# A change to a kernel

A Trainium2 kernel in raw Bass. Each change is traced through the code before it is run; then its result is given, and at the end why.

## The inputs

From the reference program:

~~~python
D_MODEL = 1024
BATCH = 1
SEQ = 256
DEPTH = 4
N_MIXERS = 3
N_A = (DEPTH + 2) // 3
N_B = (DEPTH + 1) // 3
N_C = DEPTH // 3
EPS = 1e-6
GM_CHUNK = 128
GM_GROUPS = 8
GM_INNER = 2 * D_MODEL
GM_GROUP_DIM = GM_INNER // GM_GROUPS
MLA_HEADS = 8
MLA_Q_RANK = D_MODEL // 4
MLA_KV_RANK = D_MODEL // 8
MLA_NOPE = 128
MLA_ROPE = 64
MLA_V = 128
ROPE_THETA = 10000.0
ATTN_BLOCK = 128
HG_HEADS = 8
HG_DK = 128
HG_DV = D_MODEL // HG_HEADS
HG_CHUNK = 64
FF_DIM = 2816
CONV_W = 3
DEPTH_2 = 2
D_MIX = D_MODEL
GROUP_DIM = 64
W_A = D_MIX // 4
W_SSD = D_MIX // 2
W_CONF = D_MIX - W_A - W_SSD
A_CONV = 3
SSD_HEAD_DIM = 64
SSD_HEADS = W_SSD // SSD_HEAD_DIM
SSD_GROUPS = 2
SSD_STATE = 128
SSD_CONV = 4
SSD_CHUNK = 128
SSD_XBC = W_SSD + 2 * SSD_GROUPS * SSD_STATE
CONF_KERNEL = 31
IN_COLS = 3 * W_A + W_SSD + SSD_XBC + SSD_HEADS + 2 * W_CONF
D_FF = ((8 * D_MODEL // 3 + 127) // 128) * 128
N_EXPERTS = 8
TOP_K = 2
D_FF_EXPERT = 7 * D_MODEL // 2
MOE_BLOCK = 128
EPS_2 = 1e-5
def setup_inputs(seed=0):
    out = dict(first_inputs(seed))
    for name, value in second_inputs(seed + 1).items():
        if name != "x":
            out[name + "_2"] = value
    return out
def setup_inputs(seed=0):
    import zlib
    import numpy as np
    out = dict(_drawn_inputs(seed))
    spreads = {}
    factors = {'conf_ln_g_2': 3.507,
     'conf_ln_b_2': 4.223,
     'norm_final_2': 8.125,
     'mla_q_norm_g': 3.006,
     'ssd_norm_w_2': 3.172,
     'norm_ffn_2': 2.934}
    for name, (base, spread) in spreads.items():
        noise = np.random.default_rng([zlib.crc32(name.encode()), seed]).standard_normal(out[name].shape)
        drawn = base * np.exp(spread * noise) if base else spread * noise
        out[name] = __import__('jax').numpy.asarray(drawn.astype(out[name].dtype))
    for name, factor in factors.items():
        out[name] = (out[name] * factor).astype(out[name].dtype)
    return out
~~~

## The kernel

This version passes the check below. Parts that the changes do not touch are left out, as marked.

~~~python
from contextlib import ExitStack
import concourse.bass as bass
from concourse import mybir
import numpy as np
F32 = mybir.dt.float32
I32 = mybir.dt.int32
ALU = mybir.AluOpType
ACT = mybir.ActivationFunctionType
AX_X = mybir.AxisListType.X
P = 128
TOK = 256
D = 1024
# ... lines 13 to 15 left out
FF = 2816
KF = FF // P
GM_INNER, GM_GROUPS = 2048, 8
# ... lines 19 to 40 left out
UP_SLOTS, DOWN_SLOTS = 14, 7
SLOTS = UP_SLOTS + DOWN_SLOTS
SLOT = 4096
BUFFERS = 7
SIDE = {
# ... lines 46 to 50 left out
LAST_BATCH = len(BATCHES) - 1
LEVELS = [128, 64, 32, 16, 8, 4, 2, 1]
NEG = -1e30
RING = 4
SLAB_TILES = 16
ADA_TILES = 6 * D // P
ADA_FIRST = 16
ADA_RING = 4
ADA_DEEP = 16
FIRST_PARTS = [(0, 2), (2, 4), (4, 6), (6, 7), (7, 8)]
SLABS = {
# ... lines 62 to 68 stand in the diff
    for group in GROUPS:
        for c in range(len(UP_CHUNKS)):
            for r in group:
                if r:
                    yield r, c
                elif c + 1 < len(UP_CHUNKS):
# ... lines 75 to 79 left out
class ExpertCounts:
    def __init__(self):
        self.slot, self.made, self.parts, self.bank_made, self.needs, self.number = {}, {}, {}, {}, {}, {}
        slot = made = parts = 0
        bank, held, n = {}, {}, 0
        for step in [None] + list(expert_order()) + ["end"]:
# ... lines 86 to 96 left out
            jobs = {None: [("gather", 0)], "end": [("scatter", LAST_BATCH)]}.get(step) or SIDE.get(step, [])
            for kind, which in jobs:
                banks = {"gather": [6, 7][:(units_of(which) + 1) // 2], "flip": [6], "scatter": [7, 6, 7, 6]}[kind]
# ... lines 100 to 104 left out
        self.slots, self.units, self.part_count, self.side = slot, made, parts, n
def program_order(stages):
    out = []
    for kind, i in stages:
        if kind == "gmlp":
            out += [("gm_in", i // 3), ("gm_out", i // 3)]
        elif kind == "mla":
            out += [("mla_a", 0), ("mla_qb", 0), ("mla_kvb", 0), ("mla_o", 0)]
        elif kind == "hgrn":
            out += [("hg_in", 0), ("hg_o", 0)]
        elif kind == "ffn":
            out += [("ff_up", i), ("ff_down", i)]
# ... lines 117 to 123 stand in the diff
STAGES = [("ada", 0), ("gmlp", 0), ("ffn", 0), ("mla", 1), ("ffn", 1), ("hgrn", 2), ("ffn", 2),
          ("gmlp", 3), ("ffn", 3), ("final_1", 0),
          ("hybrid", 0), ("swiglu", 0), ("hybrid", 1), ("moe", 1), ("final_2", 0)]
def column_layout():
    at, n = {}, 0
    for name, cols in [
        ("ada_b", DEPTH * 48), ("mix_g", DEPTH * KD), ("ffn_g", DEPTH * KD),
        ("gm_ln_g", 2 * KG), ("gm_ln_b", 2 * KG), ("q_norm", 2), ("kv_norm", 1), ("hg_lb", DEPTH * KD),
        ("hg_norm", 1), ("ff_conv", DEPTH * KF * 8), ("final_g", KD), ("norm_mix_2", 2 * KD),
# ... lines 133 to 136 left out
    ]:
        at[name] = n
        n += cols
    return at, n
COL, NCOL = column_layout()
CONST = {"ident": 0, "ones": P, "mean": 3 * P, "tri": 4 * P, "mask": 5 * P, "neg": 13 * P, "sel": 14 * P,
         "iota": 22 * P, "prior": 23 * P, "expert": 23 * P + 8, "base": 23 * P + 16,
         "nth": 23 * P + 16 + len(MORE), "fold": 23 * P + 16 + 2 * len(MORE),
         "first": 24 * P + 16 + 2 * len(MORE)}
# ... lines 146 to 151 stand in the diff
        self.seen = {}
        self.made = 0
    def tick(self):
        self.made += 1
        return self.sem
    def own(self, eng):
        eng.wait_ge(self.sem, self.made)
    def wait(self, eng, n=1):
        self.seen[eng] = self.seen.get(eng, 0) + n
        eng.wait_ge(self.sem, self.seen[eng])
    def now(self, eng):
        return self.seen.get(eng, 0)
    def skip(self, eng, n):
        self.seen[eng] = self.seen.get(eng, 0) + n
def build(nc, ins, out, stages=STAGES):
    order = program_order(stages)
    first_slab, n = {}, 0
    for sec in order:
        first_slab[sec] = n
        n += SLABS[sec[0]][0]
    with ExitStack() as ctx:
        def sb(name, shape, dt=F32):
            return ctx.enter_context(nc.sbuf_tensor(name, shape, dt))
        def sem(name):
            return ctx.enter_context(nc.semaphore(name))
        ring = sb("ring", [P, RING, SLAB_TILES * P])
        X = sb("X", [P, KD, TOK])
        HT = sb("HT", [P, 2 * KD, TOK])
        H, T = HT[:, 0:KD, :], HT[:, KD:2 * KD, :]
        C = sb("C", [P, 4, 2, TOK])
        A = sb("A", [P, 32, TOK])
        B = sb("B", [P, 64, TOK])
        R = sb("R", [P, TOK])
        S = sb("S", [P, 2, TOK])
        dg = sb("dg", [P, 2, P])
        UW = sb("UW", [P, KD * (TOK + 4) + 2 * GM_GROUPS * P])
# ... lines 188 to 203 left out
        ps = [ctx.enter_context(nc.psum_tensor(f"ps{i}", [P, 512], F32)) for i in range(8)]
# ... lines 205 to 215 left out
        w_ready = [sem(f"w_ready{b}") for b in range(RING)]
# ... lines 217 to 229 left out
        slab_done = sem("slab_done")
        pe_done = Count(sem("pe_done"))
        free_act = sem("free_act")
        free_dve = sem("free_dve")
# ... lines 234 to 253 left out
        silu_done = Count(sem("silu_done"))
# ... lines 255 to 265 left out
        prob_made = Count(sem("prob_made"))
        prob_turned = Count(sem("prob_turned"))
        prob_copied = Count(sem("prob_copied"))
        head_made = Count(sem("head_made"))
# ... lines 270 to 275 stand in the diff
        moe_ready = [sem(f"moe_ready{b}") for b in range(BUFFERS)]
        moe_used = sem("moe_used")
        up_done = sem("up_done")
        gate_done = sem("gate_done")
# ... lines 280 to 340 left out
        place = B[:, 20, :].rearrange("p (t c) -> p t c", t=2)
        gplace = [B[:, 21, :].rearrange("p (t c) -> p t c", t=2), dtw[:, :].rearrange("p (t c) -> p t c", t=2)]
        gplace_t = [B[:, 22, :], R[:, :]]
        y_slot = [B[:, 24:28, :].rearrange("p a c -> p (a c)"), cact[:, :]]
# ... lines 345 to 356 stand in the diff
        tokens_of = [2, 0, 1, 2, 0, 1, 2, 1]
        y_bank = [3, 4, 4, 3, 4, 4, 3]
        y_bank_free = [0, 0, 2, 1, 3, 5, 4]
        spare = [B[:, 4:8, :].rearrange("p a c -> p (a c)"), B[:, 28:32, :].rearrange("p a c -> p (a c)"),
# ... lines 361 to 364 left out
        batch_of = {r: b for b, rounds in enumerate(BATCHES) for r in rounds}
# ... lines 366 to 372 left out
        def parts_before(r, c):
            if isinstance(r, int):
                return counts.parts[r, c]
# ... lines 376 to 384 left out
            return spot[:, f * UNIT:(f + n) * UNIT]
        squares_c = C[:, :, :, :].rearrange("p a b t -> p (a b) t")
        h_total = KD * sum(kind not in ("ada", "final_1", "moe") for kind, _ in stages)
        block = ctx.enter_context(nc.Block())
# ... lines 389 to 395 stand in the diff
            before[sec] = dict(total)
            if sec[0] == "hy_in":
                total["dve"] += 7
                total["act"] += 3
# ... lines 400 to 404 left out
            banks, who = bank_uses(sec[0])
            total[who] += banks
        before["moe"] = total
        slabs_before_moe = n
        @block.sync
        def _(sp):
            sp.dma_start(cact[:, :], ins["c_rows"]).then_inc(c_ready, 16)
            sp.dma_start(X[:, :, :], ins["x"]).then_inc(in_ready, 16)
            sp.dma_start(vec[:, 0:VEC_FIRST], ins["vectors"][:, 0:VEC_FIRST]).then_inc(vec_ready, 16)
            sp.dma_start(con[:, 0:CONST_FIRST], ins["constants"][:, 0:CONST_FIRST]).then_inc(con_ready, 16)
            first_pairs = ins["w_ada"][0:ADA_FIRST].rearrange("(q k) p c -> k p q c", q=2)
            parts = 0
            for k in range(KD):
                sp.dma_start(B[:, 8 * k:8 * k + 8, :].rearrange("p (q a) t -> p q (a t)", q=2), first_pairs[k])\
                  .then_inc(ada_first[k], 16)
                lo, hi = FIRST_PARTS[parts]
                if hi == k + 1:
                    sp.dma_start(ring[:, :, lo * 256:hi * 256],
                                 ins["w_gm_in"][0:RING, :, lo * 256:hi * 256].rearrange("s p c -> p s c"))\
                      .then_inc(w_first[parts], 16)
                    parts += 1
            for name, use in order:
                n, tiles = SLABS[name]
                g0 = first_slab[(name, use)]
                src = ins["w_" + name]
                s = 0
                if name == "hy_in":
                    sp.wait_ge(slab_done, g0 - RING)
                    sp.dma_start(dtw[:, :], ins["w_dt"][use]).then_inc(dt_ready, 16)
                if (name, use) == ("gm_in", 1):
                    sp.dma_start(wsbs[:, :], ins["spatial"][:, 1, :]).then_inc(spatial_ready, 16)
                if g0 == 0:
                    sp.dma_start(flat_c, src[RING]).then_inc(w_ready[0], 16)
                    for b in range(1, RING):
                        sp.wait_ge(slab_done, b + 1)
                        sp.dma_start(ring[:, b, 0:tiles * P], src[RING + b]).then_inc(w_ready[b], 16)
                    sp.dma_start(wsbs[:, :], ins["spatial"][:, 0, :]).then_inc(spatial_ready, 16)
                    sp.dma_start(vec[:, VEC_FIRST:NCOL], ins["vectors"][:, VEC_FIRST:NCOL]).then_inc(vec_rest, 16)
                    s = 2 * RING
                rounds = (n - s) // RING
                if rounds > 1:
                    with sp.Fori(0, rounds) as i:
                        for b in range(RING):
                            g = g0 + s + b
                            sp.wait_ge(slab_done, i * RING + (g - RING + 1))
                            sp.dma_start(ring[:, g % RING, 0:tiles * P],
                                         src[i * RING + (use * n + s + b)]).then_inc(w_ready[g % RING], 16)
                    s += rounds * RING
                if g0 == 0:
                    sp.dma_start(con[:, CONST_FIRST:NCONST], ins["constants"][:, CONST_FIRST:NCONST]).then_inc(con_rest, 16)
                    sp.dma_start(posi[:, :], ins["positions"]).then_inc(positions_ready, 16)
                for t in range(s, n):
                    g = g0 + t
# ... lines 458 to 465 stand in the diff
                for j in range(count):
                    n = first + j
                    b = (at + j) % BUFFERS if isinstance(r, int) else n % BUFFERS
                    if not isinstance(r, int) or at + j >= BUFFERS:
                        sp.wait_ge(moe_used, at + (j - BUFFERS + 1))
# ... lines 471 to 477 stand in the diff
                        sp.wait_ge(u_turned, 2)
                    src = ins["w_moe_up"][e * UP_SLOTS + n] if n < UP_SLOTS else \
                        ins["w_moe_down"][e * DOWN_SLOTS + (n - UP_SLOTS)]
                    sp.dma_start(slot_of[b], src).then_inc(moe_ready[b], 16)
            chosen = {0: 0}
            for r, c in expert_order():
                if r not in chosen:
                    sp.wait_ge(plan_ready, 1)
                    for q in next(group for group in GROUPS if r in group):
                        if q:
                            chosen[q] = sp.value_load(plan_i[0:1, TURN[q]:TURN[q] + 1], min_val=0, max_val=EXPERTS - 1)
                slots(r, c, chosen[r])
            sp.wait_ge(plan_ready, 2)
            end = sp.value_load(plan_i[0:1, ENTRIES:ENTRIES + 1], min_val=EXPERTS, max_val=ENTRIES)
# ... lines 492 to 495 left out
            h_ready.wait(sp, h_total - KD)
            for m in range(4):
                h_ready.wait(sp, 2)
                sp.dma_start(out[:, 2 * m:2 * m + 2, :], H[:, 2 * m:2 * m + 2, :]).then_inc(out_done, 16)
            sp.wait_ge(out_done, 64)
        @block.gpsimd
        def _(pool):
            pool.wait_ge(slab_done, RING)
# ... lines 504 to 508 left out
            for i in range(DEPTH - 1):
                pool.wait_ge(slab_done, first_slab[("ff_up", i)])
# ... lines 511 to 518 left out
        def _(pe):
            mm = nc.tensor.matmul
            def slab_wait(g, r=0):
                pe.wait_ge(w_ready[g % RING], r * 16 + 16 * (g // RING))
            def banks_back(sec):
                pe.wait_ge(free_act, before[sec]["act"])
                pe.wait_ge(free_dve, before[sec]["dve"])
            def bank_wait(sec, m, r=0):
                _, who = bank_uses(sec[0])
                pe.wait_ge({"act": free_act, "dve": free_dve}[who], r + (before[sec][who] + m - 3))
# ... lines 529 to 542 left out
            def first_product(sec, shifted, sums):
                g0 = first_slab[sec]
                n = TOK + 1 if shifted else TOK
                slab_wait(g0)
                for j in range(2):
                    bank = ps[5 * j]
# ... lines 549 to 561 left out
            def gemm(sec, slabs=None, behind=lambda: None):
                g0 = first_slab[sec]
                count = slabs or SLABS[sec[0]][0]
                for t in range(1, min(4, count)):
                    slab_wait(g0 + t)
# ... lines 567 to 573 left out
                if rounds > 1:
                    with pe.Fori(0, rounds) as i:
                        for b in range(4):
                            slab_wait(g0 + s + b, i)
                            bank_wait(sec, s + b, i * 4)
                            pair(ps[b], (g0 + s + b) % RING, H).then_inc(slab_done, 1)
                    s += rounds * 4
                for t in range(s, count):
                    slab_wait(g0 + t)
                    bank_wait(sec, t)
                    pair(ps[t % 4], (g0 + t) % RING, H).then_inc(slab_done, 1)
            def gemm_deep(sec, src, kt, per_tile, tile_wait):
                g0 = first_slab[sec]
                per_slab = kt // per_tile
                s = 0
                for m in range(4):
                    if m >= 2:
                        pe.wait_ge(free_dve, before[sec]["dve"] + m - 1)
                    for j in range(2):
                        bank = ps[7][:, 0:TOK] if m == 3 and j else ps[4 + m % 2][:, j * TOK:(j + 1) * TOK]
                        for part in range(per_tile):
                            g = g0 + s
                            slab_wait(g)
                            for k in range(per_slab):
                                kk = part * per_slab + k
                                if m == 0 and j == 0:
                                    tile_wait(kk)
                                last = mm(bank, ring[:, g % RING, k * P:(k + 1) * P], src[:, kk, :],
# ... lines 602 to 607 stand in the diff
                    slab_wait(g0 + m)
                    if tile_wait is None and m == 0:
                        banks_back(sec)
                    elif tile_wait is not None:
                        pe.wait_ge(free_act, before[sec]["act"] - 3 + m)
                    for j in range(2):
                        bank = ps[7][:, 0:TOK] if m == 3 and j else ps[m][:, j * TOK:(j + 1) * TOK]
                        for k in range(KD):
                            if tile_wait is not None and m == 0 and j == 0:
                                tile_wait(k)
                            last = mm(bank, ring[:, (g0 + m) % RING, k * 256 + j * P:k * 256 + j * P + P],
                                      src[:, k, :], start=(k == 0), stop=(k == KD - 1))
# ... lines 620 to 626 left out
            def token_sums(col, tiles, wait=lambda n: None, bank=6):
# ... lines 628 to 644 left out
            def summed(bank=6):
                token_sums(0, [S[:, 0, :]], lambda n: sq_ready.wait(pe), bank).then_inc(stat_done.sem, 1)
# ... lines 647 to 661 left out
            def two_norms():
                def sums():
# ... lines 664 to 666 left out
            def gmlp(i):
# ... lines 668 to 684 left out
                for m in range(1 if i else RING, GM_GROUPS + 1):
                    slab = flat_c if (i, m) == (0, RING) else ring[:, (g0 + m) % RING, :]
                    slab_wait(g0 + m)
# ... lines 688 to 700 left out
                for m in range(GM_GROUPS + 1, 2 * GM_GROUPS):
                    slab_wait(g0 + m)
                    bank_wait(sec, m)
                    pair(ps[m % 4], (g0 + m) % RING, H).then_inc(slab_done, 1)
# ... lines 705 to 720 left out
                gemm_deep(("gm_out", j), A, KG, 1, product_wait)
            def ffn(i):
                gemm(("ff_up", i))
                gemm_deep(("ff_down", i), A, KF, 2, lambda k: g_ready.wait(pe))
# ... lines 725 to 731 stand in the diff
                    slab_wait(g0 + t)
                    bank_wait(sec, t)
                    for j in range(3 - t):
                        for k in range(KD):
# ... lines 736 to 738 left out
                            last = mm(ps[t][:, j * TOK:(j + 1) * TOK], ring[:, (g0 + t) % RING, o:o + P], H[:, k, :],
                                      start=(k == 0), stop=(k == KD - 1))
                    last.then_inc(slab_done, 1)
                sec = ("mla_qb", 0)
                pe.wait_ge(free_act, before[("mla_a", 0)]["act"] + 1)
                for s in range(2):
                    g = first_slab[sec] + s
                    slab_wait(g)
# ... lines 747 to 765 left out
                slab_wait(g)
                for b in range(4):
                    pe.wait_ge(free_act, before[("mla_qb", 0)]["act"] + 5 + b)
# ... lines 769 to 773 left out
                for b in range(4):
                    if b == 3:
                        pe.wait_ge(free_dve, before[sec]["dve"] + 1)
# ... lines 777 to 803 left out
                pe.wait_ge(free_act, before[("mla_o", 0)]["act"] - 4)
                pe.wait_ge(free_dve, before[("mla_kvb", 0)]["dve"] + 4)
                for h in range(3):
                    scores(h)
                pe.wait_ge(free_act, before[("mla_o", 0)]["act"])
# ... lines 809 to 816 left out
            def hgrn(i):
# ... lines 818 to 820 left out
                def half(m, j):
                    if j == 0:
                        slab_wait(g0 + m)
# ... lines 824 to 833 left out
                def products(n):
                    if n < 0:
                        pe.wait_ge(free_act, before[sec]["act"] + 8)
# ... lines 837 to 880 left out
            def hybrid(i):
                sec, g0 = ("hy_in", i), first_slab[("hy_in", i)]
                a0, d0 = before[sec]["act"], before[sec]["dve"]
                def half(t, j):
                    if j == 0:
                        slab_wait(g0 + t)
                        if 4 <= t < 10:
                            pe.wait_ge(free_dve, d0 + max(t - 4, 1))
# ... lines 889 to 937 left out
                def outputs():
                    diff_made.skip(pe, 1)
                    dve_pe.wait(pe)
                    for q in range(4):
                        bank, c = ps[5 + 2 * (q // 2)], (q % 2) * TOK
# ... lines 943 to 963 left out
                def conf_sums():
                    dve_pe.wait(pe)
                    token_sums(0, [A[:, 4, :], A[:, 5, :]], bank=7).then_inc(pe_act.sem, 1)
# ... lines 967 to 980 left out
                pe.wait_ge(free_act, before[sec]["act"])
                for m in range(4):
                    slab_wait(g0 + m)
                    if m == 1:
                        pe.wait_ge(free_dve, before[sec]["dve"])
                    for j in range(2):
                        bank = ps[7][:, 0:TOK] if m == 3 and j else ps[m][:, j * TOK:(j + 1) * TOK]
# ... lines 988 to 998 left out
            def moe(_):
# ... lines 1000 to 1028 left out
                def bank_back(kind, which, part):
                    pe.wait_ge(side_taken, counts.needs[kind, which, part])
# ... lines 1031 to 1164 left out
        def _(act):
            af = nc.scalar.activation
            ends = []
            def step(ins):
                ins.then_inc(act_step.tick(), 1)
                act_step.own(act)
# ... lines 1171 to 1196 left out
            def norm(kind, i):
                _, shift, _, _, _ = norm_of(kind, i)
                if kind == "final_2":
                    act.wait_ge(last_summed, ends[0])
# ... lines 1201 to 1259 left out
            def ffn(i):
# ... lines 1261 to 1263 left out
                def one(m, b, i4):
# ... lines 1265 to 1268 left out
                    act.wait_ge(free_dve, i4 + (f0 + b))
                    src = first if isinstance(m, int) and m == 0 else ps[b % 4]
# ... lines 1271 to 1275 left out
                    act.wait_ge(free_dve, i4 + (f0 + b + 1))
# ... lines 1277 to 1356 left out
            def hgrn(_):
# ... lines 1358 to 1367 left out
                def two(k):
                    return A[:, k:k + 2, :].rearrange("p a t -> p (a t)")
# ... lines 1370 to 1377 left out
                def take(n):
# ... lines 1379 to 1383 left out
                    else:
                        L = LEVELS[n]
                        for lo in range(0, P, 2 * L):
                            for b in range(4):
                                src = ps[4 + b][lo:lo + L, :].rearrange("p (h t c) -> p h t c", t=2, c=P)
# ... lines 1389 to 1422 left out
                act.wait_ge(free_act, before[("hg_in", 0)]["act"] + 14)
# ... lines 1424 to 1434 left out
            def hybrid(i):
# ... lines 1436 to 1459 left out
                act.wait_ge(free_dve, d0 + 3)
# ... lines 1461 to 1467 left out
                act.wait_ge(free_dve, d0 + 5)
# ... lines 1469 to 1486 left out
            def moe(_):
# ... lines 1488 to 1504 left out
                def rows(r):
                    nu, loop = units_of(r), not isinstance(r, int)
                    bank0, at = (4, 0) if loop else (y_bank[r], batch_at(r))
# ... lines 1508 to 1530 left out
        def _(dve):
            tt, ts, stt = nc.vector.tensor_tensor, nc.vector.tensor_scalar, nc.vector.scalar_tensor_tensor
            def step(ins):
                ins.then_inc(dve_step.tick(), 1)
                dve_step.own(dve)
# ... lines 1536 to 1556 left out
            def u_tiles(nxt, k, n):
                for t in range(k, k + n):
                    if nxt[0] == "final_1":
                        col = V("norm_mix_2", t)
                    else:
                        _, shift, gain, _, _ = norm_of(*nxt)
                        col = acol[:, t:t + 1] if shift is not None else vec[:, gain + t:gain + t + 1]
                    ins = ts(U[:, t, 0:TOK], X[:, t, :], col, None, ALU.mult)
                ins.then_inc(u_ready.tick(), 1)
            def next_columns(nxt):
                _, shift, gain, scale, _ = norm_of(*nxt)
                if shift is not None:
# ... lines 1569 to 1576 stand in the diff
                            ins = stt(out=X[:, k + j, :], in0=bank[:, j * TOK:(j + 1) * TOK],
                                      scalar=gcol[:, k + j:k + j + 1], in1=X[:, k + j, :], op0=ALU.mult, op1=ALU.add)
                    else:
                        xs = X[:, k:k + n, :].rearrange("p a t -> p (a t)")
                        ins = tt(xs, xs, bank[:, 0:n * TOK], ALU.add)
                    return ins
                to = squares_c if nxt[0] == "moe" else T
# ... lines 1584 to 1591 stand in the diff
                    if gain is not None:
                        step(times_gain(2 * m, 2, gain))
                        step(square(2 * m))
                        gather_squares(2 * m, 2, 1)
                if ahead:
                    if nxt[0] != "final_1":
                        next_columns(nxt)
                    u_tiles(nxt, 0, 6)
                between(3)
# ... lines 1601 to 1608 stand in the diff
                    step(times_gain(6, 1, gain))
                    step(square(6, 1))
# ... lines 1611 to 1617 stand in the diff
                    u_tiles(nxt, 7, 1)
                step(square(7, 1, to))
                gather_squares(7, 1, to=to).then_inc(sq_ready.tick(), 1)
                if gain is not None:
                    step(times_gain(7, 1, gain))
                    step(tt(T[:, 6, :], X[:, 7, :], X[:, 7, :], ALU.mult))
                    tt(S[:, 1, :], S[:, 1, :], T[:, 6, :], ALU.add).then_inc(sq_ready.tick(), 1)
                if ahead and nxt[0] != "moe":
                    u_tiles(nxt, 7, 1)
            def first_values(sec, shifted):
                step(nc.vector.tensor_copy(R[:, :], ps[6][:, TOK:512]))
                dve.wait_ge(slab_done, first_slab[sec] + 1)
# ... lines 1630 to 1639 left out
            def norm(kind, i):
                fresh, shift, gain, scale, gate = norm_of(kind, i)
# ... lines 1642 to 1668 left out
            def two_norms():
# ... lines 1670 to 1680 left out
                for k in range(KD):
                    tt(H[:, k, :], U[:, k, 0:TOK], ps[6][:, TOK:512], ALU.mult).then_inc(h_ready.sem, 1)
# ... lines 1683 to 1690 left out
            def ada_bias(lo, hi):
                dve.wait_ge(ada_used, hi)
# ... lines 1693 to 1714 left out
            def gmlp(i):
# ... lines 1716 to 1774 left out
                def between(m):
                    if i == 0 and m < 3:
                        for n in range(ADA_FIRST + 20 + 4 * m, ADA_FIRST + 24 + 4 * m):
                            ada_next(n)
                        if m == 2:
                            ada_bias(ADA_FIRST + 8, ADA_TILES)
# ... lines 1781 to 1795 left out
            def ffn(i):
                sec = ("ff_up", i)
                def one(m):
                    src = S[:, :, :].rearrange("p a t -> p (a t)") if m == 0 else ps[m % 4]
                    dve.wait_ge(act_conv, i * KF + m + 1)
                    for d in (1, 2):
# ... lines 1802 to 1806 left out
                        if d == 1:
                            ins.then_inc(conv_step, 1)
                            dve.wait_ge(conv_step, i * KF + m + 1)
                    ins.then_inc(free_dve, 1)
                    dve.wait_ge(free_dve, before[sec]["dve"] + m + 1)
# ... lines 1812 to 1820 left out
                def between(m):
                    if i == 0 and m == 2:
                        rope_angles()
                    if i + 1 < DEPTH and m < 2:
                        for t in range(n + 40 + 4 * m, n + 44 + 4 * m):
                            ada_next(t)
                        if m == 1:
                            ada_bias(n, n + ADA_TILES)
                last = i == DEPTH - 1
                nxt = ("final_1", 0) if last else (["gmlp", "mla", "hgrn"][(i + 1) % 3], i + 1)
                residual(("ff_down", i), 4, True, nxt, between, COL["final_g"] if last else None)
            def swiglu(_):
                s0 = silu_done.now(dve)
                for m in range(4):
                    dve.wait_ge(silu_done.sem, s0 + m + 1)
                    tt(A[:, m, :], C[:, m, 0, :], ps[m][:, TOK:512] if m else S[:, 1, :], ALU.mult).then_inc(free_dve, 1)
                with dve.Fori(1, KF // 4) as i:
                    for b in range(4):
# ... lines 1839 to 1849 stand in the diff
                act_done.wait(dve)
                a0 = before[("mla_a", 0)]["act"]
                dve.wait_ge(free_act, a0 + 3)
                tt(B[:, 3, :], A[:, 3, :], c, ALU.mult)
                step(tt(B[:, 4, :], A[:, 4, :], s, ALU.mult))
                for n in range(2):
                    lo, hi = 64 * n, 64 * n + 64
                    tt(A[lo:hi, 3 + 2 * n, :], B[lo:hi, 3, :], B[lo:hi, 4, :], ALU.add)
                    nc.vector.memset(A[64 - lo:128 - lo, 3 + 2 * n, :], 0.0)
                q0 = before[("mla_qb", 0)]["act"]
# ... lines 1860 to 1870 left out
                for b in range(4):
                    keys_made.wait(dve)
                    tt(A[:, 8 + 2 * b:10 + 2 * b, :], ps[(b + 3) % 4][:, :].rearrange("p (a t) -> p a t", a=2),
                       wide(R[:, :], 2), ALU.mult).then_inc(free_dve, 1)
# ... lines 1875 to 1898 left out
            def hgrn(_):
                lb = lbs[:, 0:4, :]
                src = vec[:, COL["hg_lb"]:COL["hg_lb"] + DEPTH * KD].rearrange("p (d k) -> p d k", d=DEPTH)
                step(tt(lbs[:, 4:6, :], src[:, 0:2, :], src[:, 2:4, :], ALU.max))
                step(tt(lbs[:, 4, :], lbs[:, 4, :], lbs[:, 5, :], ALU.max))
                tt(lb, src, lbs[:, 4:5, :].to_broadcast([P, 4, KD]), ALU.subtract).then_inc(dve_act.tick(), 1)
# ... lines 1905 to 1931 left out
                def differences(n):
# ... lines 1933 to 1937 left out
                    tt(to_right, right, mid, ALU.subtract).then_inc(dve_act.tick(), 1)
# ... lines 1939 to 1992 left out
            def hybrid(i):
# ... lines 1994 to 2011 left out
                def ssd_taps(t, k0, nth):
# ... lines 2013 to 2021 left out
                    ins.then_inc(free_dve, 1)
# ... lines 2023 to 2031 left out
                tt(A[:, 8:10, :].rearrange("p a t -> p (a t)"), A[:, 0:2, :].rearrange("p a t -> p (a t)"), ps[1][:, :],
                   ALU.mult).then_inc(free_dve, 1)
                dve.wait_ge(free_dve, d0 + 1)
# ... lines 2035 to 2116 left out
                tt(A[:, 12:14, :].rearrange("p a t -> p (a t)"), A[:, 10:12, :].rearrange("p a t -> p (a t)"), ps[1][:, :],
                   ALU.mult).then_inc(free_dve, 1)
                dve.wait_ge(free_dve, d0 + 6)
# ... lines 2120 to 2131 left out
                for k in range(2):
                    ins = tt(B[:, 24 + k, :], A[:, 6 + k, :], ps[2][:, k * TOK:(k + 1) * TOK], ALU.mult)
                    if k == 0:
                        ins.then_inc(free_dve, 1)
                ins.then_inc(y_made.tick(), 1)
                residual(("hy_out", i), 1, False, ("moe", 1) if i else ("swiglu", 0))
            def moe(_):
                lg, eq, one, two, l2, gt = [rt[:, n, :, :] for n in range(6)]
# ... lines 2140 to 2159 left out
                tt(chosen, one, two, ALU.add).then_inc(dve_pe.tick(), 1)
# ... lines 2161 to 2193 left out
                key = temp[:, 88:96]
# ... lines 2195 to 2253 left out
                def put_gates(b):
                    dst, at = gplace[flip_of[b]], 0
# ... lines 2256 to 2277 left out
                def take_gates(b, at):
                    dve.wait_ge(side_done, at + 1)
                    nc.vector.tensor_copy(gplace_t[flip_of[b]], ps[6][:, 0:TOK]).then_inc(side_taken, 1)
                def add(at, r=None):
                    dve.wait_ge(side_taken, at)
                    for m in range(4):
                        dve.wait_ge(side_done, at + (m + 1))
                        xs = X[:, 2 * m:2 * m + 2, :].rearrange("p a t -> p (a t)")
                        tt(xs, xs, ps[7 - m % 2][:, :], ALU.add).then_inc(side_taken, 1)
                        if r is not None:
                            dve.wait_ge(side_taken, at + (m + 1))
                            tt(squared[m], X[:, 2 * m:2 * m + 2, :], X[:, 2 * m:2 * m + 2, :], ALU.mult)\
                                .then_inc(last_squared, 1)
# ... lines 2291 to 2332 left out
            for b in range(CREDIT):
                nc.vector.memset(small[:, 48 + b:49 + b], 0.0).then_inc(free_act, 1)
                nc.vector.memset(small[:, 56 + b:57 + b], 0.0).then_inc(free_dve, 1)
            run({"norm": norm, "two_norms": two_norms, "ada": ada, "gmlp": gmlp, "ffn": ffn, "mla": mla, "hgrn": hgrn,
                 "hybrid": hybrid, "swiglu": swiglu, "moe": moe})
def columns(v):
    v = np.ascontiguousarray(v).reshape(-1, P)
    return v.T
def pairs(w):
    n = w.shape[1] // 256
    return w.reshape(KD, P, n, 256).transpose(2, 1, 0, 3).reshape(n, P, KD * 256)
def gate_and_value(w):
    k, n = w.shape
    return w.reshape(k, 2, n // 256, P).transpose(0, 2, 1, 3).reshape(k, n)
# ... lines 2347 to 2352 stand in the diff
        return np.zeros(shape, np.float32)
    a = {}
    a["w_ada"] = f["ada_w"].transpose(0, 2, 1).reshape(DEPTH * ADA_TILES, P, D)
    a["c_rows"] = np.broadcast_to(f["c"].reshape(1, D), (P, D))
    a["w_gm_in"] = np.concatenate([pairs(np.concatenate([w[:, :256], w[:, GM_INNER:], w[:, 256:GM_INNER]], 1))
                                   for w in f["gm_w_in"]])
    a["w_gm_out"] = np.concatenate([deep(w, 16) for w in f["gm_w_out"]])
    w = f["mla_w_a"][0]
    r1, r2 = w[:, 384:416], w[:, 416:448]
    a["w_mla_a"] = pairs(np.concatenate([w[:, :384], r1, r2, r1, r2, r2, r1, r2, r1, zeros(D, P)], 1))
    w = f["mla_w_qb"][0].reshape(Q_RANK, HEADS, NOPE + ROPE)
    r1, r2 = w[:, :, 128:160], w[:, :, 160:192]
    w = np.concatenate([np.concatenate([r1, r2], 2).reshape(Q_RANK, 4, P), np.concatenate([r2, r1], 2).reshape(Q_RANK, 4, P),
# ... lines 2366 to 2374 left out
    a["w_ff_down"] = np.concatenate([deep(w, KF // 2) for w in f["ff_w_down"]])
    hy = []
    for w in f["w_in_2"]:
        x, b, c = w[:, 1280:1792], w[:, 1792:2048], w[:, 2048:2304]
        value, gate = w[:, 2312:2568], w[:, 2568:]
        hy.append(pairs(np.concatenate([gate, value, b, c, x, w[:, 768:1280], w[:, 256:768], w[:, :256]], 1)))
    a["w_hy_in"] = np.concatenate(hy)
    a["w_dt"] = np.stack([np.concatenate([w[:, 2304:2312], zeros(D, UNIT - SSD_HEADS)], 1).reshape(KD, P, UNIT)
# ... lines 2383 to 2389 stand in the diff
        wide = w[..., :3072].reshape(2, 4, 2, P, 3, 4, 256).transpose(4, 1, 3, 2, 5, 0, 6).reshape(12, P, SLOT)
        rest = w[..., 3072:].reshape(2, 2, 4, P, 4, 128).transpose(1, 3, 2, 4, 0, 5).reshape(2, P, SLOT)
        up += [wide, rest]
    a["w_moe_up"] = np.concatenate(up)
    w = f["moe_w_down_2"][0]
    wide = w[:, :3072].reshape(EXPERTS, 3, 4, 8, UNIT, D).transpose(0, 1, 3, 2, 4, 5).reshape(EXPERTS, 3072, D)
    rest = w[:, 3072:].reshape(EXPERTS, 4, 4, UNIT, D).transpose(0, 2, 1, 3, 4).reshape(EXPERTS, 512, D)
    a["w_moe_down"] = np.concatenate([wide, rest], 1).reshape(EXPERTS * DOWN_SLOTS, 4, P, D).transpose(0, 2, 1, 3)\
        .reshape(EXPERTS * DOWN_SLOTS, P, SLOT)
    freq = (ROPE_THETA ** (-np.arange(0, ROPE, 2, dtype=np.float32) / ROPE)).astype(np.float32)
# ... lines 2400 to 2429 left out
    assert [(n, COL[n]) for n in vectors] == list(COL.items())
# ... lines 2431 to 2464 left out
~~~

## The check

Each version is built for the chip and then run in the instruction-level simulator with its race detector on. The run must end, and the outputs must be finite and agree with the reference within bounds. A version can fail by a data race, a semaphore race, a deadlock, NaN or inf, wrong values, a read of memory that it has not written, or a refusal by the build. The simulator fills memory that was never written with NaN and refuses most reads of bytes that still belong to an earlier tile.

## Change 1, to the kernel above

~~~diff
--- before.py
+++ after.py
@@ -62,7 +62,7 @@
     "gm_in": (2 * GM_INNER // 256, 16), "gm_out": (8, 16),
     "mla_a": (3, 16), "mla_qb": (2, 16), "mla_kvb": (1, 16), "mla_o": (4, 16),
     "hg_in": (16, 16), "hg_o": (4, 16), "ff_up": (KF, 16), "ff_down": (16, KF // 2),
-    "hy_in": (11, 16), "hy_out": (4, 16), "sw_up": (KF, 16), "sw_down": (16, KF // 2),
+    "hy_in": (11, 16), "hy_out": (4, 16), "sw_up": (KF, 16), "sw_down": (9, 16), "sw_last": (4, KF // 2),
 }
 def expert_order():
     yield 0, 0
@@ -117,7 +117,7 @@
         elif kind == "hybrid":
             out += [("hy_in", i), ("hy_out", i)]
         elif kind == "swiglu":
-            out += [("sw_up", 0), ("sw_down", 0)]
+            out += [("sw_up", 0), ("sw_down", 0), ("sw_last", 0)]
     return out
 def first_section(kind, i):
     return program_order([(kind, i)])[0]
@@ -146,6 +146,8 @@
 NCONST = 24 * P + 16 + 2 * len(MORE) + EXPERTS
 CONST_FIRST = 5 * P
 VEC_FIRST = DEPTH * 48 + DEPTH * KD
+PAIRS = KF // 2
+PAIR_PARTS = [(0, 4), (4, 8), (8, PAIRS)]
 class Count:
     def __init__(self, sem):
         self.sem = sem
@@ -270,6 +272,8 @@
         head_copied = Count(sem("head_copied"))
         g_ready = Count(sem("g_ready"))
         act_conv = sem("act_conv")
+        weights_summed = Count(sem("weights_summed"))
+        values_summed = Count(sem("values_summed"))
         conv_step = sem("conv_step")
         plan_ready = sem("plan_ready")
         u_turned = sem("u_turned")
@@ -345,12 +349,22 @@
         flat_c = C[:, :, :, :].rearrange("p a b t -> p (a b t)")
         flat_a = A[:, :, :].rearrange("p a t -> p (a t)")
         ring_flat = ring[:, :, :].rearrange("p a t -> p (a t)")
+        last_out = first_slab[("hy_out", 1)]
+        pair_free = [max((b - last_out) % RING for b in (2 * q, 2 * q + 1)) + 1 for q in range(2)]
+        ring_order = sorted(range(2), key=lambda q: pair_free[q])
         slot_of = [flat_a[:, KE * P:KE * P + SLOT], HT[:, :, :].rearrange("p a t -> p (a t)"),
                    B[:, 48:64, :].rearrange("p a t -> p (a t)"), B[:, 32:48, :].rearrange("p a t -> p (a t)"),
-                   ring_flat[:, SLOT:2 * SLOT], ring_flat[:, 0:SLOT], UW[:, 0:SLOT]]
+                   ring_flat[:, ring_order[0] * SLOT:(ring_order[0] + 1) * SLOT],
+                   ring_flat[:, ring_order[1] * SLOT:(ring_order[1] + 1) * SLOT], UW[:, 0:SLOT]]
         squared = [B[:, 4 + 2 * m:6 + 2 * m, :] if m < 2 else B[:, 24 + 2 * m:26 + 2 * m, :] for m in range(4)]
         gate_buf = [flat_c[:, u * TOK:(u + 1) * TOK] for u in range(4)]
         hidden = [flat_c[:, 4 * TOK + u * TOK:4 * TOK + (u + 1) * TOK] for u in range(4)]
+        seven_t = B[:, 32:54, :].rearrange("p a t -> p (a t)").rearrange("p (n k c) -> p n k c", n=4, c=P)
+        seven_s = [b.rearrange("p (n k c) -> p n k c", n=4, c=P)
+                   for b in (A[:, 22:30, :].rearrange("p a t -> p (a t)"), flat_c)]
+        A4 = A[:, 0:KF, :].rearrange("p (k j) (t c) -> p k j t c", j=2, t=2)
+        def seven_w(g):
+            return ring[:, g % RING, :].rearrange("p (n k c) -> p n k c", n=4, c=P)
         counts = ExpertCounts()
         assert counts.slots == RANKS * SLOTS
         LOOP_SIDE = 6
@@ -389,7 +403,7 @@
         def bank_uses(name):
             n = SLABS[name][0]
             who = {"gm_in": "act", "mla_a": "act", "mla_qb": "act", "mla_kvb": "act", "hg_in": "act"}.get(name, "dve")
-            banks = {"gm_out": 4, "ff_down": 4, "sw_down": 4, "mla_qb": 8}.get(name, n)
+            banks = {"gm_out": 4, "ff_down": 4, "sw_down": 3, "sw_last": 1, "mla_qb": 8}.get(name, n)
             return banks, who
         before, total = {}, dict(freed)
         for sec in order:
@@ -458,8 +472,6 @@
                     sp.wait_ge(slab_done, g - RING + 1)
                     sp.dma_start(ring[:, g % RING, 0:tiles * P], src[use * n + t])\
                       .then_inc(w_ready[g % RING], 16)
-            last_out = first_slab[("hy_out", 1)]
-            assert last_out % RING == 2
             def slots(r, c, e):
                 at = slots_before(r, c)
                 first, count = (UP_SLOTS, DOWN_SLOTS) if c == "down" else (sum(n for n, _ in UP_CHUNKS[:c]), UP_CHUNKS[c][0])
@@ -471,7 +483,7 @@
                     elif at + j == 3:
                         sp.wait_ge(slab_done, last_out + 1)
                     elif at + j == 4:
-                        sp.wait_ge(slab_done, last_out + 2)
+                        sp.wait_ge(slab_done, last_out + pair_free[ring_order[0]])
                     elif at + j == 5:
                         sp.wait_ge(slab_done, slabs_before_moe)
                     elif at + j == 6:
@@ -602,6 +614,44 @@
                                           start=(kk == 0), stop=(kk == kt - 1))
                             last.then_inc(slab_done, 1)
                             s += 1
+            def gemm_seven(sec, tile_wait):
+                g0 = first_slab[sec]
+                for m in range(3):
+                    x, y = ps[4 + 2 * (m % 2)], ps[5 + 2 * (m % 2)]
+                    if m == 2:
+                        pe.wait_ge(free_dve, before[sec]["dve"] + 1)
+                    for part, (lo, hi) in enumerate(PAIR_PARTS):
+                        g = g0 + 3 * m + part
+                        slab_wait(g)
+                        w, sums = seven_w(g), seven_s[(3 * m + part) % 2]
+                        jobs = [(x, 0, w, 0, lambda k: A4[:, k, 0, 0, :]), (x, 1, w, 1, lambda k: A4[:, k, 1, 0, :]),
+                                (y, 0, w, 3, lambda k: seven_t[:, 3, k, :]), (y, 2, sums, 0, lambda k: seven_t[:, 0, k, :]),
+                                (x, 3, sums, 1, lambda k: seven_t[:, 1, k, :]),
+                                (y, 1, sums, 2, lambda k: seven_t[:, 2, k, :]),
+                                (x, 2, sums, 3, lambda k: A4[:, k, 1, 1, :])]
+                        for n, (bank, at, stationary, kind, moving) in enumerate(jobs):
+                            if n == 2 and m == 0:
+                                values_summed.wait(pe)
+                            elif n == 3:
+                                weights_summed.wait(pe)
+                            for k in range(lo, hi):
+                                if m == 0 and n < 2:
+                                    tile_wait(2 * k + n)
+                                last = mm(bank[:, at * P:(at + 1) * P], stationary[:, kind, k - lo, :], moving(k),
+                                          start=(n in (0, 2) and k == 0), stop=(n in (6, 5) and k == PAIRS - 1))
+                        last.then_inc(slab_done, 1)
+            def gemm_last(sec, src, before_banks):
+                g0 = first_slab[sec]
+                pe.wait_ge(free_dve, before_banks)
+                for j in range(2):
+                    for part in range(2):
+                        g = g0 + 2 * j + part
+                        slab_wait(g)
+                        for k in range(PAIRS):
+                            kk = part * PAIRS + k
+                            last = mm(ps[6 + j][:, 0:TOK], ring[:, g % RING, k * P:(k + 1) * P], src[:, kk, :],
+                                      start=(kk == 0), stop=(kk == KF - 1))
+                        last.then_inc(slab_done, 1)
             def gemm_out(sec, src, tile_wait=None):
                 g0 = first_slab[sec]
                 for m in range(4):
@@ -725,7 +775,8 @@
             def swiglu(_):
                 gemm(("sw_up", 0))
                 made = before[("sw_up", 0)]["dve"]
-                gemm_deep(("sw_down", 0), A, KF, 2, lambda k: pe.wait_ge(free_dve, made + k + 1))
+                gemm_seven(("sw_down", 0), lambda k: pe.wait_ge(free_dve, made + k + 1))
+                gemm_last(("sw_last", 0), A, before[("sw_down", 0)]["dve"] + 2)
             def mla(i):
                 sec, g0 = ("mla_a", 0), first_slab[("mla_a", 0)]
                 for t in (1, 2):
@@ -1569,8 +1620,45 @@
                     nc.vector.tensor_copy(U[:, :, TOK:TOK + 1], mod[:, shift:shift + KD].rearrange("p (k o) -> p k o", o=1))
                     step(stt(out=acol[:, :], in0=mod[:, scale:scale + KD], scalar=1.0, in1=vec[:, gain:gain + KD],
                              op0=ALU.add, op1=ALU.mult))
-            def residual(sec, per_bank, gated, nxt, between=lambda m: None, gain=None):
+            def value_sums(part, made):
+                lo, hi = PAIR_PARTS[part]
+                made(2 * hi)
+                a, t = A4[:, lo:hi], seven_t[:, :, lo:hi, :]
+                tt(t[:, 0], a[:, :, 0, 1, :], a[:, :, 0, 0, :], ALU.subtract)
+                step(tt(t[:, 2], a[:, :, 1, 1, :], a[:, :, 0, 1, :], ALU.subtract))
+                step(tt(t[:, 1], a[:, :, 1, 1, :], t[:, 0], ALU.subtract))
+                tt(t[:, 3], a[:, :, 1, 0, :], t[:, 1], ALU.subtract).then_inc(values_summed.tick(), 1)
+            def weight_sums(sec, n):
+                lo, hi = PAIR_PARTS[n % 3]
+                g = first_slab[sec] + n
+                if n > 1:
+                    dve.wait_ge(slab_done, g - 1)
+                dve.wait_ge(w_ready[g % RING], 16 * (g // RING))
+                w, sums = seven_w(g)[:, :, 0:hi - lo, :], seven_s[n % 2][:, :, 0:hi - lo, :]
+                tt(sums[:, 2], w[:, 0], w[:, 2], ALU.subtract)
+                step(tt(sums[:, 0], w[:, 2], w[:, 3], ALU.add))
+                step(tt(sums[:, 1], sums[:, 0], w[:, 0], ALU.subtract))
+                tt(sums[:, 3], w[:, 1], sums[:, 1], ALU.subtract).then_inc(weights_summed.tick(), 1)
+            def seven_out(m):
+                x, y = ps[4 + 2 * (m % 2)], ps[5 + 2 * (m % 2)]
+                one, u, uu, o = H[:, 0, 0:P], H[:, 0, P:TOK], H[:, 1, :], H[:, 2:4, :].rearrange("p a t -> p (a t)")
+                def two(ap):
+                    return ap.rearrange("p (o t) -> p o t", o=1).to_broadcast([P, 2, P])
+                step(nc.vector.tensor_copy(one, x[:, 0:P]))
+                tt(o[:, 0:P], one, x[:, P:2 * P], ALU.add)
+                step(tt(u, one, x[:, 3 * P:4 * P], ALU.add))
+                step(tt(uu.rearrange("p (o t) -> p o t", o=2), two(u), y[:, P:3 * P].rearrange("p (o t) -> p o t", o=2), ALU.add))
+                tt(o[:, P:2 * P], uu[:, P:2 * P], x[:, 2 * P:3 * P], ALU.add)
+                step(tt(o[:, 2 * P:4 * P].rearrange("p (o t) -> p o t", o=2), two(uu[:, 0:P]),
+                        y[:, 0:4 * P].rearrange("p (o t) -> p o t", o=2)[:, :, 0:P], ALU.add))
+                return o
+            def residual(sec, per_bank, gated, nxt, between=lambda m: None, gain=None, seven=None):
                 g0 = first_slab[sec]
+                ends = [g0 + per_bank * (m + 1) for m in range(4)]
+                half_end = g0 + 3 * per_bank + per_bank // 2
+                if seven:
+                    g1 = first_slab[seven]
+                    ends, half_end = [g0 + 3, g0 + 6, g0 + 9, g1 + 4], g1 + 2
                 def add(m, k, n, bank):
                     if gated:
                         for j in range(n):
@@ -1584,8 +1672,9 @@
                 ahead = nxt[0] in ("final_1", "moe") or early(*nxt)
                 for m in range(3):
                     between(m)
-                    dve.wait_ge(slab_done, g0 + per_bank * (m + 1))
-                    add(m, 2 * m, 2, ps[m] if per_bank == 1 else ps[4 + m % 2]).then_inc(free_dve, 1)
+                    dve.wait_ge(slab_done, ends[m])
+                    bank = ps[m] if per_bank == 1 else ps[4 + m % 2]
+                    add(m, 2 * m, 2, seven_out(m) if seven else bank).then_inc(free_dve, 1)
                     dve.wait_ge(free_dve, before[sec]["dve"] + m + 1)
                     step(square(2 * m, to=to))
                     gather_squares(2 * m, 2, to=to)
@@ -1601,8 +1690,8 @@
                 if per_bank == 1:
                     half_done.wait(dve)
                 else:
-                    dve.wait_ge(slab_done, g0 + 3 * per_bank + per_bank // 2)
-                step(add(3, 6, 1, ps[3] if per_bank == 1 else ps[5]))
+                    dve.wait_ge(slab_done, half_end)
+                step(add(3, 6, 1, ps[3] if per_bank == 1 else ps[6] if seven else ps[5]))
                 step(square(6, 1, to))
                 gather_squares(6, 1, to=to)
                 if gain is not None:
@@ -1611,7 +1700,7 @@
                     step(gather_squares(6, 1, 1))
                 if ahead:
                     u_tiles(nxt, 6, 1)
-                dve.wait_ge(slab_done, g0 + per_bank * 4)
+                dve.wait_ge(slab_done, ends[3])
                 add(3, 7, 1, ps[7]).then_inc(free_dve, 1)
                 dve.wait_ge(free_dve, before[sec]["dve"] + 4)
                 if nxt[0] == "moe":
@@ -1839,11 +1928,20 @@
                         dve.wait_ge(silu_done.sem, i * 4 + (s0 + b + 1))
                         tt(A[:, bass.ds(i * 4 + b, 1), :].rearrange("p a t -> p (a t)"), C[:, b, 0, :],
                            ps[b][:, TOK:512], ALU.mult).then_inc(free_dve, 1)
+                def made(n):
+                    dve.wait_ge(free_dve, before[("sw_up", 0)]["dve"] + n)
+                value_sums(0, made)
+                value_sums(1, made)
+                weight_sums(("sw_down", 0), 0)
                 for m in range(KF // 4 * 4, KF):
                     dve.wait_ge(silu_done.sem, s0 + m + 1)
                     tt(A[:, m, :], C[:, m % 4, 0, :], ps[m % 4][:, TOK:512], ALU.mult).then_inc(free_dve, 1)
                 silu_done.skip(dve, KF)
-                residual(("sw_down", 0), 4, False, ("hybrid", 1))
+                value_sums(2, made)
+                def between(m):
+                    for n in ((1, 2, 3, 4), (5, 6, 7), (8,), ())[m]:
+                        weight_sums(("sw_down", 0), n)
+                residual(("sw_down", 0), 4, False, ("hybrid", 1), between, seven=("sw_last", 0))
             def mla(_):
                 s, c = B[:, 60, :], B[:, 61, :]
                 tt(B[:, 0:2, :], S[:, :, :], S[:, :, :], ALU.mult).then_inc(latent_squared.tick(), 1)
@@ -2347,6 +2445,15 @@
 def deep(w, tiles):
     parts = w.shape[0] // P // tiles
     return w.reshape(parts, tiles, P, 8, P).transpose(3, 0, 2, 1, 4).reshape(8 * parts, P, tiles * P)
+def in_sevens(w):
+    parts = []
+    for m in range(3):
+        pairs_ = w[:, 256 * m:256 * m + 256].reshape(PAIRS, 2, P, 2, P).transpose(3, 1, 2, 0, 4).reshape(4, P, PAIRS, P)
+        for lo, hi in PAIR_PARTS:
+            slab = np.zeros((4, P, 4, P), np.float32)
+            slab[:, :, :hi - lo] = pairs_[:, :, lo:hi]
+            parts.append(slab.transpose(1, 0, 2, 3).reshape(P, 16 * P))
+    return np.stack(parts)
 def lay_out(v):
     f = {k: np.asarray(a) for k, a in v.items()}
     def zeros(*shape):
@@ -2383,7 +2490,8 @@
                           .transpose(1, 0, 2).reshape(P, KD * UNIT) for w in f["w_in_2"]])
     a["w_hy_out"] = np.concatenate([pairs(w) for w in f["w_out_2"]])
     a["w_sw_up"] = pairs(gate_and_value(np.concatenate([f["ffn_w_gate_2"][0], f["ffn_w_up_2"][0]], 1)))
-    a["w_sw_down"] = deep(f["ffn_w_down_2"][0], KF // 2)
+    a["w_sw_down"] = in_sevens(f["ffn_w_down_2"][0])
+    a["w_sw_last"] = deep(f["ffn_w_down_2"][0], KF // 2)[12:]
     up = []
     for g, u in zip(f["moe_w_gate_2"][0], f["moe_w_up_2"][0]):
         w = np.stack([g, u]).reshape(2, 4, KD, UNIT, EF).transpose(0, 2, 1, 3, 4).reshape(2, KD, P, EF)
~~~

### Trace

**Step 1. Hunks in order.**
- `SLABS`: `sw_down` goes from 16 slabs of 11 tiles to 9 of 16. `sw_last` is new, 4 of 11.
- `program_order`: adds `("sw_last", 0)`.
- Constants: `PAIRS`=11, parts (0,4), (4,8), (8,11).
- Two new Counts: `weights_summed`, `values_summed`.
- Views: `ring_order`, `pair_free`, slots 4 and 5; `seven_t` on B 32:54, `seven_s` on A 22:30 and `flat_c`, `A4` on A 0:22.
- `bank_uses`: 3 + 1 banks for `free_dve`.
- `slots`: the assert goes, and the slot 4 wait is computed.
- PE: `gemm_seven` (banks 4 to 7), `gemm_last` (6, 7).
- DVE: `value_sums`, `weight_sums`, `seven_out` (scratch in H 0:4), and new end values in `residual`.
- `swiglu` on PE and DVE, and the host packing.

**Step 2. Slab numbering.** The first program has 2·24 + 4·38 + 10 + 20 = 230 slabs. Then come hy_in 230, hy_out 241, sw_up 245, sw_down 267, sw_last 276, hy_in(1) 280, hy_out(1) 291, end 295. The old start of hy_out(1) was 294, and 294%4 = 2 agrees with the removed assert. Is the new ring reuse by the expert slots right? hy_out slabs 291 to 294 lie in ring buffers 3, 0, 1, 2. `pair_free[0]` = max(1,2)+1 = 3 and `pair_free[1]` = max(3,0)+1 = 4, so the order is [0,1]. Slot 4 becomes ring buffers 0 and 1 and waits for 291+3 = 294, when slabs 292 and 293 are read. Slot 5 (buffers 2 and 3) waits for `slabs_before_moe` = 295. Both waits cover their buffers.

**Step 3. DMA of the new slabs.** sw_down: n=9, two Fori rounds with `src[i*4+b]`, then t=8. Each waits `slab_done` ≥ g-3. sw_last: one round only, so it is unrolled, width 11·128. `deep(w,11)` gives 16 slabs; `[12:]` is output tiles 6 and 7, two parts each. The shapes agree.

**Step 4. Packing.** Rows reshape to (11,2,P), so row = (2k+j)·128+p; columns are i·128+c. The transpose (3,1,2,0,4) makes kind = 2i+j. So w0=A11, w1=A12, w2=A21, w3=A22. The slab is (P, kind, k, c), which matches `seven_w`. The last part holds 3 pairs plus zeros, and both readers stop at hi-lo = 3.

**Step 5. Algebra.** Take a[j,t] as B(j+1)(t+1). t0 = B12-B11, t2 = B22-B12, t1 = B22-t0, t3 = B21-t1. Sums: S0=A21+A22, S1=S0-A11, S2=A11-A21, S3=A12-S1. The banks hold x0=A11·B11=P1, x1=A12·B21=P2, x2=S3·B22=P3, x3=S1·t1=P6; y0=A22·t3=-P4, y1=S2·t2=P7, y2=S0·t0=P5. `seven_out`: C11=P1+P2; u=P1+P6; uu=(u+P7, u+P5); C12=u+P5+P3; the last add takes y columns 0:128 and 256:384, giving u+P7-P4 and u+P7+P5. These are Winograd's C21 and C22. The layout of `o` (tile 2m both token halves, then tile 2m+1) matches `bank[:, 0:n*TOK]`.

**Step 6. PSUM flags.** Can a start wipe an open sum? Start is set only for n=0 in x and n=2 in y, at k=0, which occurs only in part 0. They are the first writes to their banks for that m. As the Trainium skill's PSUM page states, a start clears the whole bank's bits and later groups in disjoint columns overwrite where clear, then add. Stops are on n=6 (x) and n=5 (y), each the bank's last job. Outputs cover all 128 partitions. No sum is lost.

**Step 7. Bank hand-over.** m=0 uses 4/5, m=1 uses 6/7, m=2 uses 4/5 after `free_dve` ≥ before+1, which `residual` raises on its m=0 add, after every PSUM read of `seven_out(0)`. `gemm_last` waits before+2, the m=1 add, before writing 6. The DVE reads 6 at `half_end` = g1+2 while the PE writes 7. Final 7 is read at g1+4. The following statistic into bank 6 waits on `sq_ready`, ticked after tile 7. If next products start early in banks 0 and 5, `u_tiles` comes after the m=2 reads. Counts 3+1 match the `before+4` wait. Earlier users of 4 to 7 precede the sw_up multiplies that `tile_wait` follows.

**Step 8. Value sums.** B is 22·256 = 5632 = 4·11·128 columns. After the Fori, 20 products exist; `made(8)` and `made(16)` are met, and part 2 waits 22 after the last two products. t0 and t2 precede a `step`, t1 has one too. The unticked t0 is followed by a ticked operation on the same FIFO engine, whose completion is waited. Ticks: 3; PE waits at n==2 in m=0: 3. Raw A tiles are waited by `tile_wait(2*k+n)`; job 6 reads tile 2k+1, already covered.

**Step 9. Weight sums, does anything block?** Nine calls: 0; 1-4; 5-7; 8. Nine PE waits at n==3. `weight_sums(0)` waits for slab 267's DMA, which needs `slab_done` ≥ 264, sw_up slab 18; the PE needs only 16 of the 20 products already made there. n=2 waits g0+1, n=4 waits g0+3, n=7 g0+6, n=8 g0+7; slab 6 needs sum 6 and `free_dve` +1, both already issued earlier. No cycle. For reuse, `slab_done` ≥ g-1 means slab n-2 is done, the last reader of that `seven_s`. Ring reuse by DMA follows `slab_done`, which follows the PE's wait on `weights_summed`, hence the DVE read of the ring.

**Step 10. Is C or A 22:30 still busy?** sw_up fills only A 0:22. `weight_sums(0)`, the only one issued before the last silus, goes to A, not C. Odd n start in `between(0)`, after every silu was waited and every product with C was waited by `made(22)`. B 32:54 during swiglu: the writers in left-out hybrid lines are not visible, but those stages precede on PE and DVE.

**Step 11. H scratch.** H 0:4 is written after `slab_done` ≥ g0+3, so sw_up has finished reading H. Each `seven_out` operation has at most one PSUM input. `two(u)` is a [P,1,128] broadcast like the existing `lbs` one. Between rounds, the m add is waited through `free_dve` before H is overwritten. The dependent reads of one, u, uu and o each come after a `step`.

**Step 12. Other users of moved counts.** `hy_in` loops take `g0` symbolically; `dtw` waits g0-4. Whether left-out moe lines name a ring half directly cannot be seen. Two semaphores more, whose total is not printed. fp32 Winograd rounding grows slightly; expert choice could flip only on a near tie.

**Step 13. Weighing.** No fault was found in order, flags, algebra or slots. The riskiest new access is the DVE's overwrite of `seven_s` under PE reads, closed by `dve.wait_ge(slab_done, g - 1)`. What remains is unseen lifetimes of B 32:54 and rounding at the router. The forecast is that the version will pass.

Verdict before the run: it passes the check (chance of passing: 84 in 100).

### Result

The version passed the check. It also gave the right result on a Trainium2 chip.

## Why change 1 passed

A near version failed with a data race:

~~~text
RaceCondition: Single-core race (core 0)
READ(A) without proper synchronization with prior op WRITE(A) which is DVE instruction #1563, but this READ is only synchronized with DVE instructions through #1561.
Prior Instruction I-17495 : DVE TensorTensor wait:S[silu_done]>=109 out=[dt.float32@A_set+5120:[[8192, 128], [1, 256]]] in=[dt.float32@C_set:[[2048, 128], [1, 256]], dt.float32@ps0_set+256:[[512, 128], [1, 256]]] op=AluOpType.mult  update:S[free_dve]++1
[cut]
~~~

From that version to this one:

~~~diff
--- before.py
+++ after.py
@@ -1621,6 +1621,7 @@
                     step(stt(out=acol[:, :], in0=mod[:, scale:scale + KD], scalar=1.0, in1=vec[:, gain:gain + KD],
                              op0=ALU.add, op1=ALU.mult))
-            def value_sums(part):
+            def value_sums(part, made):
                 lo, hi = PAIR_PARTS[part]
+                made(2 * hi)
                 a, t = A4[:, lo:hi], seven_t[:, :, lo:hi, :]
                 tt(t[:, 0], a[:, :, 0, 1, :], a[:, :, 0, 0, :], ALU.subtract)
@@ -1928,6 +1929,8 @@
                         tt(A[:, bass.ds(i * 4 + b, 1), :].rearrange("p a t -> p (a t)"), C[:, b, 0, :],
                            ps[b][:, TOK:512], ALU.mult).then_inc(free_dve, 1)
-                value_sums(0)
-                value_sums(1)
+                def made(n):
+                    dve.wait_ge(free_dve, before[("sw_up", 0)]["dve"] + n)
+                value_sums(0, made)
+                value_sums(1, made)
                 weight_sums(("sw_down", 0), 0)
                 for m in range(KF // 4 * 4, KF):
@@ -1935,5 +1938,5 @@
                     tt(A[:, m, :], C[:, m % 4, 0, :], ps[m % 4][:, TOK:512], ALU.mult).then_inc(free_dve, 1)
                 silu_done.skip(dve, KF)
-                value_sums(2)
+                value_sums(2, made)
                 def between(m):
                     for n in ((1, 2, 3, 4), (5, 6, 7), (8,), ())[m]:
~~~

Most exposed are the new Vector reads of `A4` right behind the Vector products that fill it. `value_sums` now begins with `made(2 * hi)`, a `free_dve` wait for 8, 16 and 22 products. The last two, tiles 20 and 21, are issued immediately before `value_sums(2, made)`, and its operands cover tiles 16 to 21.

The near version had no such wait. Its message names the write as I-17495, DVE #1563: offset 5120 / 256 = tile 20, the first of those two products. It updates only `free_dve`, while the read is synchronized through #1561. The reader is cut off; it is likely the first subtraction of `value_sums(2)`. `silu_done` covers the input of the product, not its output. The message supplies the checker's rule, and the Trainium skill's VectorE page says the same: the DRAIN does not make a same-engine read-after-write safe.

The other reuses also have waits. `dve.wait_ge(slab_done, g - 1)` holds each `seven_s` buffer until slab n-2 is consumed; `weights_summed` precedes the products that use the sums; `free_dve` at +1 and +2 hands back banks 4/5 and 6. Starts fall only on the first write to each bank, so no open sum loses its bits. What the near version would do on a chip is not run.

The trace in hindsight. The forecast was right. Step 8 decided it: `made(22)` after the last two products is exactly the wait the near version lacked, though step 13 ranked the reuse of `seven_s` as riskier.

Step 9 is false in "the PE needs only 16 of the 20 products": `bank_wait` for sw_up slab 18 asks for 18 - 3 = 15. The absence of a cycle still stands.

Steps 7, 10 and 12 rested partly on left-out lines: earlier users of banks 4 to 7, lifetimes of B 32:54, ring halves in the moe code, and semaphore space. The check found no fault there, and the rounding doubt is settled within its bounds; the chip result was right too.

To carry over. When a change adds a Vector read of tiles that earlier Vector instructions write, check for a wait or an explicit drain that proves those writes complete, up to the last tile read (a wait on their own completion count or on that of a later Vector operation); the wait on a write's own input and queue order do not cover that write.
